# A change to a kernel

A Trainium2 kernel in raw Bass. Each change is traced through the code before it is run; then its result is given, and at the end why.

## The inputs

From the reference program:

~~~python
D_MODEL = 1024
BATCH = 1
SEQ = 1024
DEPTH = 2
N_META = 16
D_MIX = 1024
FOURIER_HEADS = 4
FOURIER_HEAD_DIM = 64
D_FOURIER = FOURIER_HEADS * FOURIER_HEAD_DIM
POOL_WINDOWS = (2, 4, 8, 16)
N_POOL_GROUPS = 4
POOL_GROUP_DIM = 64
D_POOL = N_POOL_GROUPS * POOL_GROUP_DIM
MLA_HEADS = 4
QK_NOPE_DIM = 128
QK_ROPE_DIM = 64
V_HEAD_DIM = 128
D_ATTN = MLA_HEADS * V_HEAD_DIM
Q_LORA_RANK = 384
KV_LORA_RANK = 256
ROPE_THETA = 10000.0
QUERY_BLOCK = 128
NORM_EPS = 1e-6
IN_SIZES = (D_FOURIER, D_FOURIER, D_POOL, D_POOL, Q_LORA_RANK, KV_LORA_RANK, QK_ROPE_DIM, D_ATTN)
D_IN = 2 * D_FOURIER + 2 * D_POOL + Q_LORA_RANK + KV_LORA_RANK + QK_ROPE_DIM + D_ATTN
DEPTH_2 = 1
PLE_DIM = 256
N_BRANCHES = 4
BRANCH_WIDTH = D_MODEL // 4
HEAD_DIM = 64
N_HEADS = BRANCH_WIDTH // HEAD_DIM
S5_GROUP_CH = 16
S5_GROUPS = BRANCH_WIDTH // S5_GROUP_CH
S5_STATE = 64
RWKV_DECAY_LORA = 64
RWKV_AAA_LORA = 64
RWKV_GATE_LORA = 128
D_FF = 4 * D_MODEL
QBLOCK = 128
LN_EPS = 1e-5
def setup_inputs(seed=0):
    out = dict(first_inputs(seed))
    for name, value in second_inputs(seed + 1).items():
        if name != "x":
            out[name + "_2"] = value
    return out
def setup_inputs(seed=0):
    import zlib
    import numpy as np
    out = dict(_drawn_inputs(seed))
    spreads = {}
    factors = {'q_norm_w': 3.501, 'kv_norm_w': 2.747}
    for name, (base, spread) in spreads.items():
        noise = np.random.default_rng([zlib.crc32(name.encode()), seed]).standard_normal(out[name].shape)
        drawn = base * np.exp(spread * noise) if base else spread * noise
        out[name] = __import__('jax').numpy.asarray(drawn.astype(out[name].dtype))
    for name, factor in factors.items():
        out[name] = (out[name] * factor).astype(out[name].dtype)
    return out
~~~

## The kernel

This version passes the check below. Parts that the changes do not touch are left out, as marked.

~~~python
from contextlib import ExitStack, contextmanager
import numpy as np
import concourse.bass as bass
from concourse import mybir
F32 = mybir.dt.float32
I32 = mybir.dt.int32
FR = mybir.dt.float32r
ACT = mybir.ActivationFunctionType
ALU = mybir.AluOpType
AX = mybir.AxisListType.X
P = 128
D = 1024
KT = D // P
SEQ = 1024
META = 16
L1 = SEQ + META
CH1 = 348
NC1 = 3
TP = CH1 * NC1
CH2 = 512
NC2 = 2
QT = 104
# ... lines 23 to 28 left out
MLA_HEADS = 4
MLA_SCALE = (128 + 64) ** -0.5
HALF = L1 // 2 + 1
F_IN, P_IN, CKV, CQ, KR, F_GATE, P_GATE, A_GATE, KRS = 0, 2, 4, 6, 9, 10, 12, 14, 18
# ... lines 33 to 35 left out
class Core:
# ... lines 37 to 39 left out
        self.psum = ctx.enter_context(nc.psum_tensor("psum", [P, 8, 512], F32))
        self.named = {}
        self.tensors = 0
    def sb(self, name, shape, dt=F32):
        self.tensors += 1
        return self.ctx.enter_context(self.nc.sbuf_tensor(f"{name}_{self.tensors}", shape, dt))
    def pair(self, name, shape):
        hi, lo = self.sb(name + "_hi", shape, FR), self.sb(name + "_lo", shape, FR)
        return (lambda k: hi[:, k, :]), (lambda k: lo[:, k, :])
    @contextmanager
    def scope(self):
        outer, self.ctx = self.ctx, ExitStack()
        with self.ctx:
            yield
        self.ctx = outer
# ... lines 55 to 59 left out
    def phase(self, *names):
        sems = [self.sem(n) for n in names]
        with self.nc.Block() as block:
            yield (block, *sems)
        with self.nc.Block() as block:
            @block.sync
            def _(sp):
                for s in sems:
                    sp.sem_clear(s)
def tile_loop(eng, n, body):
    if n > 1:
        with eng.Fori(0, n // 2) as i:
            for b in range(2):
                body(i * 2 + b, b, i)
    if n % 2:
        body(n - 1, 0, n // 2)
def gemm(core, weights, n, kt, hi, lo, nch, ch, evac, engine="scalar", store=None):
    nc = core.nc
    acc = [core.psum[:, 3 * b:3 * b + nch, 0:ch] for b in range(2)]
    with core.scope():
# ... lines 80 to 88 stand in the diff
            def _(sp):
                for b in range(min(2, n)):
                    sp.dma_start(raw[:, b], weights(b)).then_inc(w_ready[b], 16)
                if n > 3:
                    with sp.Fori(1, n // 2) as i:
                        for b in range(2):
                            sp.wait_ge(w_split, i * 2 + (b - 1))
                            sp.dma_start(raw[:, b], weights(i * 2 + b)).then_inc(w_ready[b], 16)
# ... lines 97 to 128 stand in the diff
                        eng.sem_inc(stored[b], 16)
                m0 = 0
                for count, fn in evac:
                    def body(m, b, turn, m0=m0, fn=fn):
                        eng.wait_ge(acc_done, m + (m0 + 1))
                        if store:
                            eng.wait_ge(stored[b], (turn + (m0 // 2 + 1)) * 16)
                        fn(m + m0, acc[b], b).then_inc(acc_free, 1)
                        if store:
                            eng.wait_ge(acc_free, m + (m0 + 3))
                            eng.dma_start(store[1](m + m0), store[0](b)).then_inc(stored[b], 16)
                    tile_loop(eng, count, body)
                    m0 += count
# ... lines 142 to 155 stand in the diff
        @block.scalar
        def _(act):
            for k in range(n):
                nc.scalar.activation(hi(k), src(k), ACT.Copy).then_inc(hi_ready, 1)
        @block.vector
        def _(dve):
            for k in range(n):
                dve.wait_ge(hi_ready, k + 1)
                nc.vector.tensor_tensor(lo(k), src(k), hi(k).bitcast(F32), ALU.subtract)
def rms_norm(core, src, n, count, w, dst, sq, r, ones, nch, ch, eps, rest=None):
    nc = core.nc
    T = nch * ch
    acc = core.psum[:, 0:nch, 0:ch]
    with core.phase("sq_ready", "sq_used", "var_ready", "inv_ready", "r_ready", "normed", "norm_hi",
# ... lines 170 to 184 left out
        def _(pe):
            for k in range(n):
                pe.wait_ge(sq_ready, k + 1)
                for c in range(nch):
                    last = nc.tensor.matmul(acc[:, c, :], ones[:], sq[:, k % 2, c * ch:(c + 1) * ch],
                                            start=(k == 0), stop=(k == n - 1))
                last.then_inc(sq_used, 1)
        @block.vector
        def _(dve):
# ... lines 194 to 199 left out
            for k in range(n + 1):
                if k < n:
                    if rest and k >= 2:
                        dve.wait_ge(lo_ready, k - 1)
                    to = sq[:, k % 2, 0:T] if rest else dst(k)
                    ins = nc.vector.scalar_tensor_tensor(out=to, in0=src(k), scalar=w(k), in1=r[:, 0:T],
# ... lines 206 to 212 left out
def load(core, pairs):
    with core.phase("loaded") as (block, loaded):
        @block.sync
        def _(sp):
            for dst, src in pairs:
                sp.dma_start(dst, src).then_inc(loaded, 16)
            sp.wait_ge(loaded, 16 * len(pairs))
def first_block(core, io, h, ident, ones):
    nc = core.nc
    with core.scope():
        vecs = core.sb("vecs", [P, 15])
        with nc.Fori(0, LAYERS) as layer:
            with core.scope():
                slots = core.sb("proj_slots", [P, N_PROJ1, TP])
# ... lines 227 to 229 left out
                def to_slot(func):
                    def fn(m, acc, b):
                        dst = slots[:, bass.ds(m, 1), :].rearrange("p a (c n) -> p (a c) n", c=NC1)
                        return nc.scalar.activation(dst, acc, func)
                    return fn
                with core.scope():
                    hi, lo = core.pair("hn", [P, KT, TP])
                    rms_norm(core, lambda k: h[:, k, :], KT, D, lambda k: vecs[:, k:k + 1],
# ... lines 238 to 245 stand in the diff
                hm = h[:, bass.ds(m, 1), :].rearrange("p a (c n) -> p (a c) n", c=NC1)
# ... lines 247 to 256 stand in the diff
            r = core.sb("r", [P, TP])
# ... lines 258 to 266 stand in the diff
    z = core.sb("z_time_major", [QT, NQ, 2, 2, P])
    bd = core.sb("block_diagonal", [P, 4, P])
    dft = core.sb("dft_head", [P, 2, P])
    wqk = core.sb("wqk", [P, 5, 256])
    small = core.sb("softmax_small", [P, 4, 2])
    with core.phase("zeroed") as (block, zeroed):
        @block.vector
        def _(dve):
            nc.vector.memset(bd[:], 0.0).then_inc(zeroed, 1)
# ... lines 276 to 283 left out
    rms_norm(core, lambda k: slots[:, CQ + k, :], 3, 384, lambda k: vecs[:, 8 + k:9 + k],
             lambda k: slots[:, CQ + k, :], sq, r[:], ones, NC1, CH1, EPS)
    rms_norm(core, lambda k: slots[:, CKV + k, :], 2, 256, lambda k: vecs[:, 11 + k:12 + k],
             lambda k: slots[:, CKV + k, :], sq, r[:], ones, NC1, CH1, EPS)
    fourier_and_pool(core, io, slots, mix, z, bd, dft, rope, vecs, sq, r)
# ... lines 289 to 305 stand in the diff
    widths = [HA, HALF - HA]
    tab = sq[0:QT, :, 0:2 * HALF]
    PAD = POOL_MAX // 2
    inv = mix[:, 2:4, 0:L1]
    win_a = flat(mix[:, 4:6, :])[:, 0:L1 + 2 * PAD]
    win_b = flat(mix[:, 6:8, :])[:, 0:L1 + 2 * PAD]
    with core.phase("z_done", "z_saved", "tab0", "tab1", "tab_used", "even_saved", "spectrum_ready",
# ... lines 313 to 317 left out
        def _(sp):
            sp.dma_start(inv, io["inv_count"]).then_inc(inv_loaded, 16)
            for t in range(NQ):
                if t >= 2:
                    sp.wait_ge(tab_used, t - 1)
                sp.dma_start(tab[:, t % 2, :], io["dft_time"][t]).then_inc(tab_ready[t % 2], 16)
# ... lines 324 to 401 left out
        def _(pool):
            done = [0]
            def step(ins):
                ins.then_inc(pool_step, 1)
                done[0] += 1
                pool.wait_ge(pool_step, done[0])
            def window_sum(dst, src, reach, half):
                lo, hi = PAD - reach, PAD + L1 + reach
# ... lines 410 to 413 left out
            for j in range(2):
# ... lines 415 to 422 left out
                    window_sum(win_a, win_b, 0, 4)
                for rows, win in ((slice(0, 64), win_b), (slice(64, P), win_a)):
# ... lines 425 to 433 stand in the diff
    nc = core.nc
    qn, kn, qr, qrs = (slots[:, i, :] for i in range(4))
    kr = slots[0:64, KR, :]
    qr, qrs = qr[0:64], qrs[0:64]
    v = z.rearrange("p t j a n -> p (t j a n)")[:, 0:NQ * P].rearrange("p (t n) -> p t n", t=NQ)
    acc = [core.psum[:, 0:3, 0:CH1], core.psum[:, 3:6, 0:CH1]]
    hd = layer * MLA_HEADS + head
# ... lines 441 to 443 left out
        def _(sp):
            sp.dma_start(wqk[:], io["w_head"][bass.ds(hd, 1)].rearrange("a p k n -> (a p) k n")) \
                .then_inc(wqk_loaded, 16)
# ... lines 447 to 493 left out
    mx, nmx, total, inv = (small[0:QT, i, :] for i in range(4))
# ... lines 495 to 578 left out
def tile_columns(w, cols=P):
# ... lines 580 to 585 left out
    inv = f32(1.0) / (10000.0 ** (np.arange(0, 64, 2) / 64.0)).astype(f32)
# ... lines 587 to 601 left out
        ident=np.eye(P)).items()}
# ... lines 603 to 608 left out
    cols = np.concatenate([f_in, p_in, ckv, cq, kr, kr, f_gate, p_gate, a_gate, kr[swap], kr[swap]])
# ... lines 610 to 632 left out
LEVELS = 7
# ... lines 634 to 638 left out
SC = 8
NCH = T2 // SC
# ... lines 641 to 643 left out
KSPAD = NCH // 2
def chain(eng, sem):
    done = [0]
    def link(ins):
        done[0] += 1
        ins.then_inc(sem, 1)
        eng.wait_ge(sem, done[0])
# ... lines 651 to 656 left out
        vecs = core.sb("vecs2", [P, int(V_END)])
# ... lines 658 to 679 left out
def w_tile(io, name, first=0):
# ... lines 681 to 740 left out
    for kind, branch in ((0, BR_FOX), (1, BR_STICK)):
# ... lines 742 to 744 left out
                def _(sp):
                    sp.dma_start(qk[:], io["proj2"][bass.ds(pair * 3 + (P_ATT + 6 * kind), 3)]
                                 .rearrange("m p n -> p m n")).then_inc(qkv_loaded, 16)
                @block.tensor
                def _(pe):
                    pe.wait_ge(qkv_loaded, 16)
                    for t in range(NQ2):
                        last = nc.tensor.transpose(core.psum[:, t // 4, (t % 4) * P:(t % 4 + 1) * P],
                                                   qk[:, 2, t * P:(t + 1) * P], masks[:, M_IDENT, :])
                    last.then_inc(v_done, 1)
                @block.scalar
                def _(act):
                    act.wait_ge(v_done, 1)
                    nc.scalar.activation(v[:].rearrange("p (a t) n -> p a (t n)", a=2), core.psum[:, 0:2, :],
                                         ACT.Copy)
# ... lines 760 to 812 left out
    dst = ybr[rows, bass.ds(pair + branch, 1), j * P:(j + 1) * P].rearrange("p a n -> p (a n)")
    core.nc.vector.tensor_copy(dst, core.psum[rows, 6 + i % 2, 0:P]).then_inc(out_saved, 1)
def forgetting_pair(core, pair, qk, v, logits, soft, probT, key_bias, one_row, small, masks, ybr, branch):
    nc = core.nc
    steps = [(n, j) for n in range(2) for j in range(NQ2)]
    nmx, total, inv = (small[:, i, :] for i in range(3))
    with core.phase("at_scores", "at_free", "fx_bias", "fx_exp", "at_prob", "at_T", "at_Tsaved",
# ... lines 820 to 823 left out
        def _(pe):
            causal_products(core, pe, qk, v, logits, probT, masks, score_free, scores_done, prob_ready,
                            probT_done, probT_saved, out_done, out_saved)
        @block.vector
        def _(dve):
            link = chain(dve, dve_step)
            def logit(i):
# ... lines 831 to 837 left out
                ins = nc.vector.scalar_tensor_tensor(out=lg, in0=bank_pair(core, i % 2, w), scalar=ATT_SCALE,
# ... lines 839 to 877 left out
        def _(pe):
            causal_products(core, pe, qk, v, logits, probT, masks, score_free, scores_done, prob_ready,
                            probT_done, probT_saved, out_done, out_saved)
# ... lines 881 to 926 left out
def rwkv_branch(core, io, h, masks, vecs, ybr):
    nc = core.nc
    raw = core.sb("rw_raw", [P, 8, T2 + 4])
# ... lines 930 to 935 left out
    KKN, BETA, LD, LREL = 0, 2, 4, 6
# ... lines 937 to 944 left out
        def _(dve):
            nc.vector.memset(raw[:, :, 0:4], 0.0).then_inc(zeroed, 1)
            dve.wait_ge(zeroed, 1)
            for n, m in enumerate((WA, G1, R0, R0 + 1, K0, K0 + 1, V0, V0 + 1)):
                nc.vector.tensor_tensor(xs[:, m, :], raw[:, m, 3:3 + T2], rt(m), ALU.subtract).then_inc(diff, 1)
                dve.wait_ge(diff, n + 1)
                nc.vector.scalar_tensor_tensor(out=xs[:, m, :], in0=xs[:, m, :], scalar=vecs[:, V_MU + m:V_MU + m + 1],
                                               in1=rt(m), op0=ALU.mult, op1=ALU.add).then_inc(mixed, 1)
# ... lines 953 to 1031 left out
        def _(pool):
            link = chain(pool, pool_step)
            pool.wait_ge(stepped, 11)
            for j in range(2):
                link(nc.gpsimd.tensor_scalar(rt(LD + j), rt(LD + j), DECAY_SCALE, None, ALU.mult))
            link(nc.gpsimd.memset(ext[:, A_, :], 1.0))
            link(nc.gpsimd.memset(ext[:, A_, :].rearrange("p (c n) -> p c n", n=P)[:, :, 0:1], 0.0))
        @block.scalar
        def _(act):
            act.wait_ge(stepped, 2)
            nc.scalar.activation(sq, kk, ACT.Square).then_inc(sq_ready, 1)
            act.wait_ge(stepped, 5)
            nc.scalar.activation(rt(BETA, 2), rt(BETA, 2), ACT.Sqrt).then_inc(sqrt_ready, 1)
            act.wait_ge(carry, 1)
            nc.scalar.activation(mids[:, 2], mids[:, 2], ACT.Exp)
# ... lines 1047 to 1063 left out
        level = ybr[:, 0:4, :].rearrange("p a t -> p (a t)")[:, 0:LEVELS * 4 * P] \
# ... lines 1065 to 1067 left out
        inv = core.sb("inverse", [P, 3, 4, P])
# ... lines 1069 to 1071 left out
            def _(dve):
                nc.vector.memset(padded[:], 0.0).then_inc(s, 1)
# ... lines 1074 to 1111 left out
        def _(act):
            act.wait_ge(stepped, 2)
            nc.scalar.activation(sq, y, ACT.Square).then_inc(acted, 1)
            act.wait_ge(stepped, 5)
            nc.scalar.activation(mean, mean, ACT.Sqrt).then_inc(acted, 1)
def rwkv_chunk(core, chunk, masks, raw, xs, mids, state, expo, scaled, padded, tm, gram, level, inv, rhs, ybr):
# ... lines 1118 to 1120 left out
    psum = core.psum
    r, x, b, k, v = (scaled[:, i] for i in range(5))
    AT, GT, RBT, RKT = (gram[:, i] for i in range(4))
    X, XT, XY = (inv[:, i] for i in range(3))
    def four(i):
# ... lines 1126 to 1131 stand in the diff
            (block, exp_done, scaled_ready, diff_ready, pool_ready, T_done, T_saved, gram_done, gram_saved,
             level_ready, y_done, y_saved, xy_done, inv_ready, rhs_done, rhs_saved, u_done, u_saved,
             out_done, state_done, dve_step):
        @block.scalar
        def _(act):
# ... lines 1137 to 1140 left out
            nc.scalar.activation(expo[:, 2], expo[:, 2], ACT.Exp).then_inc(exp_done, 1)
            act.wait_ge(T_done, 1)
            nc.scalar.activation(tm[:, 0:2].rearrange("p a j n -> p (a j n)"), psum[:, 0, :], ACT.Copy) \
# ... lines 1144 to 1152 stand in the diff
            nc.scalar.activation(rhs[:, 1, :], psum[:, 4, 0:256], ACT.Copy, scale=-1.0).then_inc(u_saved, 1)
            act.wait_ge(out_done, 1)
            nc.scalar.activation(ybr[:, BR_RWKV:BR_RWKV + 2, here], psum[:, 5, 0:256]
                                 .rearrange("p (j n) -> p j n", j=2), ACT.Copy)
        @block.vector
        def _(dve):
# ... lines 1159 to 1161 left out
            nc.vector.tensor_tensor(b, raw[:, 2:4, there], expo[:, 1], ALU.mult).then_inc(scaled_ready, 1)
# ... lines 1163 to 1165 left out
            nc.vector.tensor_tensor(x, raw[:, 0:2, there], expo[:, 2], ALU.mult).then_inc(scaled_ready, 1)
# ... lines 1167 to 1169 left out
            nc.vector.tensor_tensor(X, bank(3), four(M_LOW0), ALU.mult).then_inc(gram_saved, 1)
            link(nc.vector.tensor_tensor(XT, AT, four(M_LEVEL), ALU.mult))
            dve.wait_ge(gram_saved, 1)
            link(nc.vector.tensor_tensor(X, four(M_IDENT), X, ALU.subtract))
            nc.vector.tensor_tensor(XT, four(M_IDENT), XT, ALU.subtract).then_inc(inv_ready, 1)
            dve.wait_ge(gram_done, 5)
            nc.vector.tensor_tensor(GT, bank(4), four(M_BEFORE), ALU.mult)
# ... lines 1177 to 1186 stand in the diff
            for j in range(2):
                nc.vector.scalar_tensor_tensor(
                    out=state[:, j, :], in0=rhs[:, 2, j * P:(j + 1) * P],
# ... lines 1190 to 1192 left out
        def _(pool):
# ... lines 1194 to 1196 left out
            for src, i in ((b, 0), (k, 1)):
                dst = padded[:, i].rearrange("p (j e) n -> p j e n", e=2)
                link(nc.gpsimd.tensor_copy(dst[0:64, :, 0, :], src[0:64]))
                link(nc.gpsimd.tensor_copy(dst[64:P, :, 1, :], src[64:P]))
            pool.wait_ge(dve_step, 1)
            for n in range(1, LEVELS):
                nc.gpsimd.tensor_tensor(level[:, n], AT, four(M_LEVEL + n), ALU.mult).then_inc(level_ready, 1)
        @block.tensor
        def _(pe):
# ... lines 1206 to 1215 left out
            for n, (lhs, rh) in enumerate(((padded[:, 0], x), (x, padded[:, 0]), (padded[:, 1], x),
                                           (padded[:, 0], r), (padded[:, 1], r))):
                for hd in range(4):
                    one, other = (lhs[:, hd // 2, :], rh[:, hd, :]) if n == 1 else (lhs[:, hd, :], rh[:, hd // 2, :])
                    last = nc.tensor.matmul(psum[:, 2 + n, hd * P:(hd + 1) * P], one, other, start=True, stop=True)
                last.then_inc(gram_done, 1)
            pe.wait_ge(T_saved, 2)
# ... lines 1223 to 1240 stand in the diff
                    hd = 2 * j + e
                    last = nc.tensor.matmul(psum[:, 3, hd * 64:(hd + 1) * 64], GT[:, hd, :],
# ... lines 1243 to 1249 stand in the diff
            last.then_inc(u_done, 1)
            pe.wait_ge(u_saved, 1)
            for j in range(2):
                nc.tensor.matmul(psum[:, 5, j * P:(j + 1) * P], state[:, j, :], r[:, j, :], start=True, stop=False)
                for e in range(2):
                    hd = 2 * j + e
                    dst = psum[64 * e:64 * e + 64, 5, j * P:(j + 1) * P]
# ... lines 1257 to 1266 left out
def s5_branch(core, io, h, masks, vecs, ybr):
# ... lines 1268 to 1273 left out
    aw = core.sb("s5_shift_powers", [P, 2, 7, 8])
# ... lines 1275 to 1284 left out
    kt = core.sb("s5_scan_tmp", [P, 2, 2, T2])
# ... lines 1286 to 1288 left out
    (dt, mag, ang, turns, sn, sh, den, nr, fre, fim, t1, t2, t3, rdn, _, _) = (tmp[:, i, :] for i in range(16))
# ... lines 1290 to 1301 left out
        def _(act):
            link = chain(act, exp_ready)
            link(nc.scalar.activation(dt, ldt, ACT.Exp))
            act.wait_ge(ang_ready, 1)
            link(nc.scalar.activation(mag, mag, ACT.Exp))
            nc.scalar.activation(sn, ang, ACT.Sin).then_inc(sin_ready, 1)
            nc.scalar.activation(sh, ang, ACT.Sin, scale=0.5).then_inc(sin_ready, 1)
# ... lines 1309 to 1405 left out
    with core.phase("u_sel", "u_saved", "f_T", "f_Tsaved", "g_done", "g_saved") as \
            (block, u_sel, ug_saved, fT, fT_saved, g_done, g_saved):
        @block.tensor
        def _(pe):
# ... lines 1410 to 1427 left out
            for g in range(S5_G):
                dst = core.psum[0:S5_CH, 4 + g // 4, (g % 4) * P:(g % 4 + 1) * P]
# ... lines 1430 to 1433 left out
        def _(act):
            for q in range(4):
                act.wait_ge(u_sel, q + 1)
                nc.scalar.activation(ug[:, 4 * q:4 * q + 4, :].rearrange("p g n -> p (g n)"), core.psum[:, q % 2, :],
                                     ACT.Copy).then_inc(ug_saved, 1)
# ... lines 1439 to 1449 left out
        def _(sp):
            sp.wait_ge(g_saved, 4)
            for i in range(SC):
                sp.dma_start(toe[S5_CH * i:S5_CH * (i + 1), :, S5_CH * i:P],
# ... lines 1454 to 1461 stand in the diff
                for t in range(8):
                    for e in range(2):
                        last = nc.tensor.matmul(
                            core.psum[64 * e:64 * e + 64, 2 * part + t // 4, (t % 4) * P:(t % 4 + 1) * P],
                            finT[:, part, t, 64 * e:64 * e + 64], ug[:, 2 * t + e, :], start=True, stop=True)
                last.then_inc(l_done, 1)
        @block.scalar
        def _(act):
            for part in range(2):
                act.wait_ge(l_done, part + 1)
                nc.scalar.activation(ks[0][:, part, :, KSPAD:].rearrange("p (a t) n -> p a t n", a=2)[:, 0],
                                     core.psum[:, 2 * part, :].rearrange("p (t n) -> p t n", t=4), ACT.Copy) \
                    .then_inc(l_saved, 1)
# ... lines 1475 to 1507 stand in the diff
    z = kt[:, 1]
    with core.phase("yg_done", "yg_saved", "ys_done", "ys_saved", "gelu_ready", "glu_done", "glu_ready") as \
            (block, yg_done, yg_saved, ys_done, ys_saved, gelu_ready, glu_done, glu_ready):
        @block.tensor
        def _(pe):
            for q in range(4):
                for g in range(4 * q, 4 * q + 4):
                    dst = core.psum[:, q, (g % 4) * P:(g % 4 + 1) * P]
# ... lines 1516 to 1563 left out
        raw = core.sb("gate_raw", [P, 2, KT, P])
        whi = core.sb("gate_hi", [P, 2, KT, P], FR)
        wlo = core.sb("gate_lo", [P, 2, KT, P], FR)
# ... lines 1567 to 1619 left out
            def _(act):
                with act.Fori(0, n_all // 2) as i:
                    for b in range(2):
                        act.wait_ge(done, i * 2 + (b + 1))
                        nc.scalar.activation(halves(gates[:, b, :]), core.psum[:, 4 * b:4 * b + 2, :], ACT.Sigmoid) \
                            .then_inc(gate_ready, 1)
# ... lines 1626 to 1687 left out
    hi, lo = core.pair("h2m", [P, KT, T2])
# ... lines 1689 to 1695 left out
        def _(sp):
            for n in range(4):
                sp.dma_start(io["merged"][:, 2 * n:2 * n + 2], merged[:, 2 * n:2 * n + 2]).then_inc(stored, 16)
            sp.wait_ge(stored, 64)
def output_and_mlp(core, io, h, vecs, ones):
# ... lines 1701 to 1707 left out
        hi, lo = core.pair("merged2", [P, KT, T2])
# ... lines 1709 to 1718 left out
    with core.scope():
        hi, lo = core.pair("h3", [P, KT, T2])
        split(core, KT, h, hi, lo)
        with core.scope():
# ... lines 1723 to 1728 left out
            with core.phase("acc_start") as (block, s):
                @block.vector
                def _(dve):
                    for k in range(KT):
                        ins = nc.vector.scalar_tensor_tensor(out=h(k), in0=h(k), scalar=float(ALPHA),
                                                             in1=ple[:, k, :], op0=ALU.mult, op1=ALU.add)
                    ins.then_inc(s, 1)
        with nc.Fori(0, 4) as quarter:
            def squared_relu(m, acc, b):
                step = core.sem("staged")
# ... lines 1739 to 1763 left out
        def _(sp):
            sp.dma_start(io["out"], core.h_all[:, :, META:META + T2]).then_inc(stored, 16)
            sp.wait_ge(stored, 16)
# ... lines 1767 to 1782 left out
        for ch in range(S5_CH):
# ... lines 1784 to 1820 left out
def build(nc, io):
    with ExitStack() as ctx:
        core = Core(nc, ctx)
        h = core.sb("h", [P, KT, TP])
        ident = core.sb("ident", [P, P])
        ones = core.sb("ones", [P, P])
        core.h_all = h
        load(core, [(h[:], io["h0"]), (ident[:], io["ident"])])
        with core.phase("zeroed") as (block, s):
            @block.vector
            def _(dve):
                nc.vector.memset(ones[:], 1.0).then_inc(s, 1)
        first_block(core, io, h, ident, ones)
        second_block(core, io, h, ones)
def kernel(**inputs):
# ... lines 1836 to 1841 left out
    arrays.update(layout_second({k: v for k, v in inputs.items() if k.endswith("_2")}))
    arrays.update(shape_tables())
    arrays.update(second_tables())
# ... lines 1845 to 1851 stand in the diff
    r = _run(nc, [arrays], core_ids=[0])
    out = r.results[0]["out_0"]
    return _np.ascontiguousarray(out.transpose(2, 1, 0).reshape(1, T2, D))
~~~

## The check

Each version is built for the chip and then run in the instruction-level simulator with its race detector on. The run must end, and the outputs must be finite and agree with the reference within bounds. A version can fail by a data race, a semaphore race, a deadlock, NaN or inf, wrong values, a read of memory that it has not written, or a refusal by the build. The simulator fills memory that was never written with NaN and refuses most reads of bytes that still belong to an earlier tile. The race detector takes semaphore waits and drains, with what follows from them, as order. Queue order serves between TensorE's matmuls and transposes, except in the row-tile case below; on another engine it does not order a compute instruction's write after an earlier compute instruction's read, whatever the distance. It also counts as data races, when nothing orders them, two engines on one PSUM bank and 32-partition quadrant, reads included; two matmuls from different row tiles of one tiling mode into one bank and quadrant; and two Pool instructions in which different Q7 cores both read or both write the same 16 partitions, the cores being counted from each operand's start partition. A wait on an engine's compute instruction covers its earlier compute instructions. Most reads of SBUF or PSUM bytes last written under another tensor's name are refused, padding included.

## Change 1, to the kernel above

~~~diff
--- before.py
+++ after.py
@@ -80,9 +80,9 @@
         raw = core.sb("w_raw", [P, 2, kt, P])
         whi = core.sb("w_hi", [P, 2, kt, P], FR)
         wlo = core.sb("w_lo", [P, 2, kt, P], FR)
-        with core.phase("w_in_slot0", "w_in_slot1", "w_taken", "w_hi_ready", "w_split", "acc_done",
+        with core.phase("w_in_slot0", "w_in_slot1", "w_taken", "w_hi_ready", "split_hi", "w_split", "acc_done",
                         "acc_free", "stored0", "stored1", "staged") as \
-                (block, w0, w1, w_taken, hi_ready, w_split, acc_done, acc_free, stored0, stored1, staged):
+                (block, w0, w1, w_taken, hi_ready, first_hi, w_split, acc_done, acc_free, stored0, stored1, staged):
             w_ready = [w0, w1]
             stored = [stored0, stored1]
             @block.sync
@@ -97,32 +97,6 @@
                 if n % 2 and n > 1:
                     sp.wait_ge(w_split, n - 2)
                     sp.dma_start(raw[:, 0], weights(n - 1)).then_inc(w_ready[0], 16)
-            @block.gpsimd
-            def _(pool):
-                def body(m, b, turn):
-                    pool.wait_ge(w_ready[b], (turn + 1) * 16)
-                    pool.wait_ge(acc_free, m + 1)
-                    pool.sem_inc(w_taken, 1)
-                    nc.gpsimd.tensor_copy(whi[:, b], raw[:, b]).then_inc(hi_ready, 1)
-                    pool.wait_ge(hi_ready, m + 1)
-                    nc.gpsimd.tensor_tensor(wlo[:, b], raw[:, b], whi[:, b].bitcast(F32), ALU.subtract) \
-                        .then_inc(w_split, 1)
-                tile_loop(pool, n, body)
-            @block.tensor
-            def _(pe):
-                pe.sem_inc(acc_free, 2)
-                def body(m, b, turn):
-                    pe.wait_ge(w_split, m + 1)
-                    pe.wait_ge(acc_free, m + 1)
-                    for k in range(kt):
-                        for part, (w, x) in enumerate(((whi, hi), (whi, lo), (wlo, hi))):
-                            for c in range(nch):
-                                last = nc.tensor.matmul(acc[b][:, c, :], w[:, b, k, :],
-                                                        x(k)[:, c * ch:(c + 1) * ch],
-                                                        start=(k == 0 and part == 0),
-                                                        stop=(k == kt - 1 and part == 2))
-                    last.then_inc(acc_done, 1)
-                tile_loop(pe, n, body)
             def read_out(eng):
                 if store:
                     for b in range(2):
@@ -142,14 +116,54 @@
                 if store:
                     for b in range(2):
                         eng.wait_ge(stored[b], 16 * ((n + 1 - b) // 2 + 1))
+            @block.gpsimd
+            def _(pool):
+                def body(m, b, turn):
+                    pool.wait_ge(w_ready[b], (turn + 1) * 16)
+                    pool.wait_ge(acc_free, m + 1)
+                    pool.sem_inc(w_taken, 1)
+                    nc.gpsimd.tensor_copy(whi[:, b], raw[:, b]).then_inc(hi_ready, 1)
+                    pool.wait_ge(hi_ready, m)
+                    if isinstance(m, int) and m == 1:
+                        pool.wait_ge(w_split, 1)
+                    nc.gpsimd.tensor_tensor(wlo[:, b], raw[:, b], whi[:, b].bitcast(F32), ALU.subtract) \
+                        .then_inc(w_split, 1)
+                if n > 1:
+                    body(1, 1, 0)
+                if n > 3:
+                    with pool.Fori(1, n // 2) as i:
+                        for b in range(2):
+                            body(i * 2 + b, b, i)
+                if n % 2 and n > 1:
+                    body(n - 1, 0, n // 2)
+            @block.vector
+            def _(dve):
+                dve.wait_ge(w_ready[0], 16)
+                nc.vector.tensor_copy(whi[:, 0], raw[:, 0]).then_inc(first_hi, 1)
+                dve.wait_ge(first_hi, 1)
+                nc.vector.tensor_tensor(wlo[:, 0], raw[:, 0], whi[:, 0].bitcast(F32), ALU.subtract) \
+                    .then_inc(w_split, 1)
+                if engine == "vector":
+                    read_out(dve)
+            @block.tensor
+            def _(pe):
+                pe.sem_inc(acc_free, 2)
+                def body(m, b, turn):
+                    pe.wait_ge(w_split, m + 1)
+                    pe.wait_ge(acc_free, m + 1)
+                    for k in range(kt):
+                        for part, (w, x) in enumerate(((whi, hi), (whi, lo), (wlo, hi))):
+                            for c in range(nch):
+                                last = nc.tensor.matmul(acc[b][:, c, :], w[:, b, k, :],
+                                                        x(k)[:, c * ch:(c + 1) * ch],
+                                                        start=(k == 0 and part == 0),
+                                                        stop=(k == kt - 1 and part == 2))
+                    last.then_inc(acc_done, 1)
+                tile_loop(pe, n, body)
             if engine == "scalar":
                 @block.scalar
                 def _(act):
                     read_out(act)
-            else:
-                @block.vector
-                def _(dve):
-                    read_out(dve)
 def split(core, n, src, hi, lo):
     nc = core.nc
     with core.phase("split_hi") as (block, hi_ready):
@@ -238,8 +252,10 @@
                              hi, slots[:, 0:2, :], slots[:, 2, :], ones, NC1, CH1, EPS, rest=lo)
                     gemm(core, win, N_PROJ1, KT, hi, lo, NC1, CH1,
                          [(F_GATE, to_slot(ACT.Copy)), (KRS - F_GATE, to_slot(ACT.Silu)), (1, to_slot(ACT.Copy))])
+                mix_life = ExitStack()
+                mix = mix_life.enter_context(nc.sbuf_tensor("mix", [P, KT, TP], F32, side="right"))
                 with core.scope():
-                    mixers(core, io, layer, slots, vecs, ident, ones)
+                    mixers(core, io, layer, slots, mix, vecs, ident, ones)
             def wout(m):
                 return io["w_out"][bass.ds(layer * KT + m, 1)].rearrange("a p k n -> (a p) k n")
             def residual(m, acc, b):
@@ -247,10 +263,8 @@
                 return nc.vector.tensor_tensor(hm, acc, hm, ALU.add)
             with core.scope():
                 hi, lo = core.pair("mix", [P, KT, TP])
-                with core.scope():
-                    mix = core.sb("mix_whole", [P, KT, TP])
-                    load(core, [(mix[:, 2 * n:2 * n + 2], io["mix"][:, 2 * n:2 * n + 2]) for n in range(4)])
-                    split(core, KT, lambda k: mix[:, k, :], hi, lo)
+                split(core, KT, lambda k: mix[:, k, :], hi, lo)
+                mix_life.close()
                 gemm(core, wout, KT, KT, hi, lo, NC1, CH1, [(KT, residual)], engine="vector")
         with core.scope():
             sq = core.sb("sq", [P, 2, TP])
@@ -258,9 +272,8 @@
             load(core, [(vecs[:, 0:8], io["final_w"])])
             rms_norm(core, lambda k: h[:, k, :], KT, D, lambda k: vecs[:, k:k + 1],
                      lambda k: h[:, k, :], sq, r[:], ones, NC1, CH1, EPS)
-def mixers(core, io, layer, slots, vecs, ident, ones):
+def mixers(core, io, layer, slots, mix, vecs, ident, ones):
     nc = core.nc
-    mix = core.sb("mix", [P, KT, TP])
     rope = core.sb("rope", [64, 2, TP])
     sq = core.sb("sq", [P, 2, TP])
     r = core.sb("r", [P, TP])
@@ -289,17 +302,6 @@
     with nc.Fori(0, MLA_HEADS) as head:
         latent_head(core, io, layer, head, slots, mix, rope, wqk, small, ident, z,
                     slots[:, F_GATE:F_GATE + 3, :])
-    with core.phase("stored", "zeroed") as (block, stored, zeroed):
-        @block.vector
-        def _(dve):
-            nc.vector.memset(mix[:, 4:8, L1:TP], 0.0).then_inc(zeroed, 1)
-        @block.sync
-        def _(sp):
-            for n in range(4):
-                if n == 2:
-                    sp.wait_ge(zeroed, 1)
-                sp.dma_start(io["mix"][:, 2 * n:2 * n + 2], mix[:, 2 * n:2 * n + 2]).then_inc(stored, 16)
-            sp.wait_ge(stored, 64)
 def fourier_and_pool(core, io, slots, mix, z, bd, dft, rope, vecs, sq, r):
     nc = core.nc
     HA = (HALF + 1) // 2
@@ -425,9 +427,10 @@
                     w = win[rows, PAD:PAD + L1]
                     step(nc.gpsimd.tensor_tensor(w, w, inv[rows, j, :], ALU.mult))
                     step(nc.gpsimd.tensor_tensor(x[rows], w, x[rows], ALU.subtract))
+            step(nc.gpsimd.memset(mix[:, 4:8, L1:TP], 0.0))
             assert done[0] == POOL_STEPS
 POOL_MAX = 16
-POOL_STEPS = 9 + 11
+POOL_STEPS = 9 + 11 + 1
 def chunks(ap):
     return ap.rearrange("p (c n) -> p c n", c=NC1)
 def latent_head(core, io, layer, head, slots, mix, rope, wqk, small, ident, z, probs):
@@ -1126,6 +1129,8 @@
         return masks[:, i, :].unsqueeze(1).broadcast_to([P, 4, P])
     def bank(i):
         return psum[:, i, :].rearrange("p (h n) -> p h n", h=4)
+    def pair_bank(i):
+        return psum[:, i, :].rearrange("p (x h n) -> p x h n", x=2, h=2)
     with core.phase("c_exp", "c_scaled", "c_diff", "c_pool", "c_T", "c_Tsaved", "c_gram", "c_gsaved",
                     "c_level", "c_y", "c_ysaved", "c_xy", "c_inv", "c_rhs", "c_rsaved", "c_u", "c_usaved",
                     "c_out", "c_state", "c_chain") as \
@@ -1144,9 +1149,11 @@
                 .then_inc(T_saved, 1)
             nc.scalar.activation(tm[:, 2].rearrange("p j n -> p (j n)"), psum[:, 1, 0:256], ACT.Copy) \
                 .then_inc(T_saved, 1)
-            for n in range(1, LEVELS):
-                act.wait_ge(y_done, n)
-                nc.scalar.activation(XY.rearrange("p h n -> p (h n)"), psum[:, 0, :], ACT.Copy).then_inc(y_saved, 1)
+            for n in range(2 * (LEVELS - 1)):
+                act.wait_ge(y_done, n + 1)
+                g = n % 2
+                nc.scalar.activation(XY[:, 2 * g:2 * g + 2, :].rearrange("p h n -> p (h n)"),
+                                     psum[:, 3 * g, 0:256], ACT.Copy).then_inc(y_saved, 1)
             act.wait_ge(rhs_done, 1)
             nc.scalar.activation(rhs[:, 0, :], psum[:, 3, 0:256], ACT.Copy).then_inc(rhs_saved, 1)
             act.wait_ge(u_done, 1)
@@ -1177,10 +1184,12 @@
             nc.vector.tensor_tensor(RBT, bank(5), four(M_UPTO), ALU.mult)
             nc.vector.tensor_tensor(RKT, bank(6), four(M_UPTO), ALU.mult).then_inc(gram_saved, 1)
             for n in range(1, LEVELS):
-                dve.wait_ge(xy_done, n)
-                if n < LEVELS - 1:
-                    link(nc.vector.tensor_tensor(X, X, bank(1), ALU.subtract))
-                nc.vector.tensor_tensor(XT, XT, bank(2), ALU.subtract).then_inc(inv_ready, 1)
+                for g in range(2):
+                    dve.wait_ge(xy_done, 2 * n + g - 1)
+                    first = 0 if n < LEVELS - 1 else 1
+                    both = inv[:, first:2, 2 * g:2 * g + 2, :]
+                    nc.vector.tensor_tensor(both, both, pair_bank(1 + 3 * g)[:, first:2], ALU.subtract) \
+                        .then_inc(inv_ready, 1)
             dve.wait_ge(state_done, 1)
             link(nc.vector.tensor_tensor(rhs[:, 2, :].rearrange("p (j n) -> p j n", j=2), state[:],
                                          psum[:, 6, 0:256].rearrange("p (j n) -> p j n", j=2), ALU.add))
@@ -1223,18 +1232,22 @@
             pe.wait_ge(gram_saved, 2)
             for n in range(1, LEVELS):
                 pe.wait_ge(level_ready, n)
-                pe.wait_ge(inv_ready, n)
-                for hd in range(4):
-                    last = nc.tensor.matmul(psum[:, 0, hd * P:(hd + 1) * P], level[:, n, hd, :], X[:, hd, :],
-                                            start=True, stop=True)
-                last.then_inc(y_done, 1)
-                pe.wait_ge(y_saved, n)
-                for hd in range(4):
-                    cols = slice(hd * P, (hd + 1) * P)
-                    if n < LEVELS - 1:
-                        nc.tensor.matmul(psum[:, 1, cols], XT[:, hd, :], XY[:, hd, :], start=True, stop=True)
-                    last = nc.tensor.matmul(psum[:, 2, cols], XY[:, hd, :], XT[:, hd, :], start=True, stop=True)
-                last.then_inc(xy_done, 1)
+                for g in range(2):
+                    pe.wait_ge(inv_ready, 1 if n == 1 else 2 * n - 2 + g)
+                    for e in range(2):
+                        hd = 2 * g + e
+                        last = nc.tensor.matmul(psum[:, 3 * g, e * P:(e + 1) * P], level[:, n, hd, :], X[:, hd, :],
+                                                start=True, stop=True)
+                    last.then_inc(y_done, 1)
+                for g in range(2):
+                    pe.wait_ge(y_saved, 2 * n + g - 1)
+                    to = pair_bank(1 + 3 * g)
+                    for e in range(2):
+                        hd = 2 * g + e
+                        if n < LEVELS - 1:
+                            nc.tensor.matmul(to[:, 0, e, :], XT[:, hd, :], XY[:, hd, :], start=True, stop=True)
+                        last = nc.tensor.matmul(to[:, 1, e, :], XY[:, hd, :], XT[:, hd, :], start=True, stop=True)
+                    last.then_inc(xy_done, 1)
             for j in range(2):
                 nc.tensor.matmul(psum[:, 3, j * P:(j + 1) * P], x[:, j, :], state[:, j, :], start=True, stop=False)
                 for e in range(2):
@@ -1243,7 +1256,7 @@
                                             tm[:, 2, j, e * 64:(e + 1) * 64], start=False, stop=(e == 1))
             last.then_inc(rhs_done, 1)
             pe.wait_ge(rhs_saved, 1)
-            pe.wait_ge(inv_ready, LEVELS)
+            pe.wait_ge(inv_ready, 2 * LEVELS - 1)
             for hd in range(4):
                 cols = slice(hd * 64, (hd + 1) * 64)
                 last = nc.tensor.matmul(psum[:, 4, cols], XT[:, hd, :], rhs[:, 0, cols], start=True, stop=True)
@@ -1454,8 +1467,8 @@
                              toe_row[:, :, 0:P - S5_CH * i]).then_inc(g_done, 16)
             sp.wait_ge(g_done, 1 + 16 * SC)
     SHIFTS = 7
-    with core.phase("l_done", "l_saved", "k_re", "k_im", "k_dve", "k_pool") as \
-            (block, l_done, l_saved, re_ready, im_ready, dve_step, pool_step):
+    DVE_TILES = 5
+    with core.phase("l_done", "l_saved", "k_dve", "k_pool") as (block, l_done, l_saved, dve_step, pool_step):
         @block.tensor
         def _(pe):
             for part in range(2):
@@ -1475,33 +1488,27 @@
                 nc.scalar.activation(ks[0][:, part, :, KSPAD:].rearrange("p (a t) n -> p a t n", a=2)[:, 1],
                                      core.psum[:, 2 * part + 1, :].rearrange("p (t n) -> p t n", t=4), ACT.Copy) \
                     .then_inc(l_saved, 1)
-        def shifts(eng, api, own, part, mine, other, step):
+        def shifts(api, own, tiles, step):
             link = chain(own, step)
-            s1, s2 = (kt[:, part, n, :].rearrange("p (t n) -> p t n", t=8) for n in range(2))
+            t0, t1 = tiles
+            s1, s2 = (kt[:, 0, n, :].rearrange("p (t n) -> p t n", t=8)[:, t0:t1] for n in range(2))
             own.wait_ge(l_saved, 4)
             for n in range(SHIFTS):
                 src, dst, d = ks[n % 2], ks[1 - n % 2], 1 << n
-                if n >= 1:
-                    own.wait_ge(other, n)
-                ar, ai = (aw[:, q, n, :].unsqueeze(2).broadcast_to([P, 8, NCH]) for q in range(2))
+                ar, ai = (aw[:, q, n, t0:t1].unsqueeze(2).broadcast_to([P, t1 - t0, NCH]) for q in range(2))
                 back = slice(KSPAD - d, KSPAD + NCH - d)
-                sr, si = src[:, 0, :, back], src[:, 1, :, back]
-                if part == 0:
-                    link(api.tensor_tensor(s1, sr, ar, ALU.mult))
-                    link(api.tensor_tensor(s2, si, ai, ALU.mult))
-                    link(api.tensor_tensor(s1, s1, s2, ALU.subtract))
-                else:
-                    link(api.tensor_tensor(s1, sr, ai, ALU.mult))
-                    link(api.tensor_tensor(s2, si, ar, ALU.mult))
-                    link(api.tensor_tensor(s1, s1, s2, ALU.add))
-                api.tensor_tensor(dst[:, part, :, KSPAD:], src[:, part, :, KSPAD:], s1, ALU.add).then_inc(mine, 1)
-                own.wait_ge(mine, n + 1)
+                sr, si = src[:, 0, t0:t1, back], src[:, 1, t0:t1, back]
+                for part in range(2):
+                    link(api.tensor_tensor(s1, sr, ai if part else ar, ALU.mult))
+                    link(api.tensor_tensor(s2, si, ar if part else ai, ALU.mult))
+                    link(api.tensor_tensor(s1, s1, s2, ALU.add if part else ALU.subtract))
+                    link(api.tensor_tensor(dst[:, part, t0:t1, KSPAD:], src[:, part, t0:t1, KSPAD:], s1, ALU.add))
         @block.vector
         def _(dve):
-            shifts(dve, nc.vector, dve, 0, re_ready, im_ready, dve_step)
+            shifts(nc.vector, dve, (0, DVE_TILES), dve_step)
         @block.gpsimd
         def _(pool):
-            shifts(pool, nc.gpsimd, pool, 1, im_ready, re_ready, pool_step)
+            shifts(nc.gpsimd, pool, (DVE_TILES, 8), pool_step)
     final = ks[SHIFTS % 2]
     yg = fin.rearrange("p a t n -> p (a t) n")
     y = kt[:, 0]
@@ -1845,7 +1852,6 @@
     arrays = {"in_" + k: _np.ascontiguousarray(v) for k, v in arrays.items()}
     io = {k[3:]: nc.dram_tensor(k, v.shape, F32, kind="ExternalInput").ap() for k, v in arrays.items()}
     io["out"] = nc.dram_tensor("out_0", (P, KT, T2), F32, kind="ExternalOutput").ap()
-    io["mix"] = nc.dram_tensor("mix_kept", (P, KT, TP), F32, kind="Internal").ap()
     io["proj2"] = nc.dram_tensor("proj2_kept", (N_PROJ2, P, T2), F32, kind="Internal").ap()
     io["merged"] = nc.dram_tensor("merged_kept", (P, KT, T2), F32, kind="Internal").ap()
     build(nc, io)
~~~

### Trace

1. Hunks in order.
- `gemm`: tile 0's split moves from Pool to DVE. A new semaphore named "split_hi" is bound to `first_hi`. Pool does m = 1..n-1 with `wait_ge(hi_ready, m)`. The PE body is unchanged, and the vector read-out joins the new DVE block.
- `first_block`, `mixers`: `mix` becomes a right-side SBUF tensor that outlives `slots`. The DRAM round trip and its load go.
- `fourier_and_pool`: the memset of `mix[:, 4:8, L1:TP]` moves to Pool's last step, and POOL_STEPS becomes 21.
- `rwkv_chunk`: the inversion is split into head pairs g = 0, 1. y uses banks 0 and 3, products use banks 1 and 4, and the y_done, y_saved, xy_done and inv_ready counts change.
- S5: `shifts` is divided by tile (0–4 DVE, 5–7 Pool) instead of by part, and the cross waits go.

2. `gemm`, tile 0. DVE runs `wait_ge(w_ready[0], 16)`, copies into `whi[:, 0]`, waits `first_hi` 1, then subtracts and raises `w_split` to 1. Can a Pool increment meet that count first? Pool at m = 1 copies, waits `hi_ready` 1, then runs `pool.wait_ge(w_split, 1)` before the subtraction that makes it 2. `m` is the Python int 1 in `body(1, 1, 0)`, so the `isinstance` branch is taken. PE's `w_split >= 1` and SP's i=1, b=0 wait of 1 can therefore only mean tile 0.

3. Later tiles. Pool's copies start at m = 1, so after the copy of m the count `hi_ready` is m, and the wait for m is exact. For m = 2, turn is 1: `w_ready[0]` 32 and `acc_free` 3. The third `acc_free` follows tile 0's read-out, after PE finished with `whi[:, 0]`. SP reloads `raw[:, 0]` at w_split 1 (DVE done reading, both instructions) and `raw[:, 1]` at 2 (Pool done). For odd n, `body(n - 1, 0, n // 2)` waits `hi_ready` n-1, the number of Pool copies. For n = 8, Fori(1, 4) covers 2..7. All tiles are done once.

4. Does a vector read-out deadlock behind the split? DVE needs only the first DMA, which SP issues without a wait, then enters `read_out`. PE gets w_split 1 and acc_free 2. No cycle. The name "split_hi" is also used by `split`, but that phase is closed before any printed `gemm` starts and each phase clears its names. The operands are SBUF at partition 0, and the same kinds of operation on FR outputs are legal on DVE.

5. `mix` life. It is opened after the first gemm's scope closes. Bytes in mixers: h 33408, ident and ones 1024, vecs 60, slots 19·4176 = 79344, mix 33408, rope 8352, sq 8352, r 4176, z 20480, bd 2048, dft 1024, wqk 5120, small 32; sum 196828, the same as before and under 208 KiB. Then h, hi, lo and mix together are about 134 KB. `mix_life.close()` comes after `split`'s phase and before `gemm`'s buffers. In the next layer the first gemm reaches about 205 KB and overwrites most of the right region under other names, so those bytes of `mix` must be rewritten before `split`.

6. Is every byte rewritten? The removed DMA read all eight rows of `mix` each layer, under that name. Its only own initialisation was `mix[:, 4:8, L1:TP]`, with rows 0:4 shipped without waiting for `zeroed`. So rows 0:4 and the real columns of 4:8 are filled by writers that are unchanged, though their lines are left out. The padding of 4:8 has its new writer in Pool. `win_a` and `win_b` span 1056 elements, so they cover row 4's (and 6's) padding; the memset follows every window step, each of which is waited by `step`. No deletion removes another writer.

7. Removed waits: `zeroed` 1 and `stored` 64, and the reload's `loaded`. They ordered only the DRAM trip; `latent_head`'s phases end in Blocks before `split` reads. The memset now precedes the heads: would a head overwrite the padding? Heads work on 10·104 = 1040 columns by `QT`; the lines themselves are left out. A finite overwrite would touch only padding columns, which are separate moving columns of the matmul. The step count 9 + 11 + 1 matches the assert; unseen waiters using POOL_STEPS only wait longer.

8. `rwkv_chunk` counts. inv_ready: 1 after the initial XT, then level n gives 2n for g=0 and 2n+1 for g=1. PE at n = 1 waits 1; at n = 2 waits 2 and 3; at n = 6 waits 10 and 11, which are level 5's. Final wait 13 = 2·7-1 is level 6, g = 1. y_done, y_saved and xy_done each rise by 2 per level; waits of 2n+g-1 give 1, 2 at n = 1 and 11, 12 at n = 6. ACT runs 12 turns with g = n % 2, matching PE's order.

9. Banks. Banks 3 and 4 held gram results read by DVE into X and GT. PE waits `gram_saved` 2, raised by RKT after the GT read, so both are free. Bank 0 is reused at the next level after the y_saved wait of the previous level; bank 3 likewise. Bank 1 is rewritten at n+1 after PE saw inv_ready 2n, bank 4 after 2n+1, both raised by the DVE reads. While ACT reads bank 0 PE writes 3; while DVE reads 1 PE writes 4. The rhs matmuls write bank 3 after y_saved 12. The u matmuls write bank 4 after inv_ready 13.

10. SBUF there. ACT overwrites an XY half after y_done of the next level, and PE's earlier matmuls complete in program order, as the Trainium skill's TensorE page states. DVE rewrites halves of X and XT after that half's xy_done, which covers the y matmuls that read X. DVE reads its previous result through PE's inv_ready wait, so the missing `link` leaves no gap. `pair_bank` gives x=0 to X and x=1 to XT; `inv[:, first:2, ...]` has matching index order. At n = 6 `first` is 1, so unwritten x=0 of that level is not used. One PSUM input, shapes [128,2,2,128]: legal under the Trainium skill's PSUM page. The dropped links come after the one Pool awaits (`dve_step` 1).

11. S5. Tiles are independent: shifts move along n within a tile's padded row, KSPAD - 64 = 0 at n = 6. `s1`, `s2` in `kt[:, 0]` are disjoint between tiles 0–4 and 5–7. Each engine writes both parts of its tiles, every operation is linked and waited, and part 1 reads `src`, never the new `dst`. The cross waits therefore have nothing left to order. The multiplication operands are the same as before for both parts.

12. No fault was found. The riskiest new access is PE's use of banks 3 and 4 in the inversion, closed by `pe.wait_ge(gram_saved, 2)` and the per-pair inv_ready waits. What remains open is the unseen writers of `mix` and the `side="right"` allocation. The forecast is that the version passes.

Verdict before the run: it passes the check (chance of passing: 87 in 100).

### Result

The version passed the check.

## Why change 1 passed

A near version failed with a semaphore race:

~~~text
SemaphoreRace: Pool (I-371) increments semaphore 113:w_hi_ready from 1 to 2 and is not ordered after DVE (I-415)'s wait for it >= 1, which can be met by DVE (I-413) (incremented it to 1) and also by this update: on hardware the wait may pass after either.
~~~

From that version to this one (the hunks that bear on the fault; 8 others are left out):

~~~diff
--- before.py
+++ after.py
@@ -81,7 +81,7 @@
         whi = core.sb("w_hi", [P, 2, kt, P], FR)
         wlo = core.sb("w_lo", [P, 2, kt, P], FR)
-        with core.phase("w_in_slot0", "w_in_slot1", "w_taken", "w_hi_ready", "w_split", "acc_done",
+        with core.phase("w_in_slot0", "w_in_slot1", "w_taken", "w_hi_ready", "split_hi", "w_split", "acc_done",
                         "acc_free", "stored0", "stored1", "staged") as \
-                (block, w0, w1, w_taken, hi_ready, w_split, acc_done, acc_free, stored0, stored1, staged):
+                (block, w0, w1, w_taken, hi_ready, first_hi, w_split, acc_done, acc_free, stored0, stored1, staged):
             w_ready = [w0, w1]
             stored = [stored0, stored1]
@@ -124,5 +124,5 @@
                     pool.sem_inc(w_taken, 1)
                     nc.gpsimd.tensor_copy(whi[:, b], raw[:, b]).then_inc(hi_ready, 1)
-                    pool.wait_ge(hi_ready, m + 1)
+                    pool.wait_ge(hi_ready, m)
                     if isinstance(m, int) and m == 1:
                         pool.wait_ge(w_split, 1)
@@ -140,6 +140,6 @@
             def _(dve):
                 dve.wait_ge(w_ready[0], 16)
-                nc.vector.tensor_copy(whi[:, 0], raw[:, 0]).then_inc(hi_ready, 1)
-                dve.wait_ge(hi_ready, 1)
+                nc.vector.tensor_copy(whi[:, 0], raw[:, 0]).then_inc(first_hi, 1)
+                dve.wait_ge(first_hi, 1)
                 nc.vector.tensor_tensor(wlo[:, 0], raw[:, 0], whi[:, 0].bitcast(F32), ALU.subtract) \
                     .then_inc(w_split, 1)
~~~

The easiest place to break is tile 0's split in `gemm`, where DVE and Pool now work side by side. In the near version DVE's copy and Pool's copy both did `.then_inc(hi_ready, 1)`, and DVE then ran `dve.wait_ge(hi_ready, 1)`. Pool's copy of tile 1 waits for `w_ready[1]` and `acc_free`, and nothing orders its increment after that DVE wait or after the increment of DVE's copy, which the wait counts. Its increment could therefore stand in for DVE's own, and DVE might subtract `whi[:, 0]` before the copy had landed. The message names this: Pool (I-371) takes `w_hi_ready` from 1 to 2, unordered after DVE (I-415)'s wait, which DVE (I-413) or that update can meet.

The rule comes from the message: a wait must not be one that can be met by an increment it does not count, when that increment is ordered neither after the wait nor after the increments the wait counts.

Here DVE's copy increments `first_hi`, which only it raises, and DVE waits on that. `hi_ready` then counts Pool copies alone, so `pool.wait_ge(hi_ready, m)` is exact: 1 at tile 1, 7 at tile 7 when n is 8. With m + 1 kept, Pool would wait for 2 after one copy and likely hang (not run).

`w_split` is still shared by both engines, but `pool.wait_ge(w_split, 1)` at m = 1 puts DVE's increment first.

On a chip. No chip run of this version is shown, and a pass in the simulator leaves that open.

The trace in hindsight. The forecast was right. Step 3 decided it, with step 2: `hi_ready` counts Pool copies only, and `w_split` is ordered at m = 1. Step 2 asked the shared-counter question of `w_split` but not of `hi_ready`, which is where the near version broke; step 12 instead named the PSUM banks as the riskiest access. Steps 6 and 7 rested on left-out lines for the other writers of `mix` and the heads' columns, and step 5 took `side="right"` on trust. The pass settles, for the simulator, that every byte of `mix` that is read has been written and that the allocation fits.

To carry over. When one tile of a counted pipeline moves to a second engine, check, on each semaphore the two engines still both raise, that every increment a wait does not count is ordered after that wait or after the increments it counts, and rebase the counts of any that now has one writer.
